# A change to a kernel

A Trainium2 kernel in Tile. Each change is traced through the code before it is run; then its result is given, and at the end why.

## The inputs

From the reference program:

~~~python
D_MODEL = 1024
BATCH = 1
SEQ = 1024
DEPTH = 1
N_MIXERS = 2
POOL_EXPAND = 2
D_POOL = POOL_EXPAND * D_MODEL
POOL_WINDOWS = (2, 4, 8, 16)
N_POOL_GROUPS = len(POOL_WINDOWS)
POOL_GROUP = D_POOL // N_POOL_GROUPS
HEAD_DIM = 64
N_HEADS = D_MODEL // HEAD_DIM
N_KV = 4
HPG = N_HEADS // N_KV
D_ATT = N_HEADS * HEAD_DIM
D_KV = N_KV * HEAD_DIM
N_BRANCH = 3
CMP_BLOCK = 32
CMP_STRIDE = 16
CMP_HIDDEN = 4 * HEAD_DIM
SEL_BLOCK = 64
SEL_TOPN = 8
WINDOW = 256
Q_BLOCK = 64
NSA_SPLITS = (D_ATT, D_KV, D_KV, D_KV, D_KV, D_KV, D_KV, D_ATT, N_BRANCH * N_HEADS)
NSA_VALUE_SLOTS = (2, 4, 6)
D_NSA_IN = sum(NSA_SPLITS)
N_POOL_LAYERS = (DEPTH + N_MIXERS - 1) // N_MIXERS
N_NSA_LAYERS = DEPTH // N_MIXERS
DN_ALPHA = (2.0 * DEPTH) ** 0.25
DN_BETA = (8.0 * DEPTH) ** -0.25
LN_EPS = 1e-5
NEG_INF = -1e30
FORCE_SCORE = 1e9
DEPTH_2 = 2
GRID_W = 64
CTX_LEN = 256
N_HEADS_2 = D_MODEL // HEAD_DIM
A_KV_HEADS = 4
A_GROUPS = N_HEADS_2 // A_KV_HEADS
A_WINDOW = 128
A_BLOCK = 128
def setup_inputs(seed=0):
    out = dict(first_inputs(seed))
    for name, value in second_inputs(seed + 1).items():
        if name != "x":
            out[name + "_2"] = value
    return out
def setup_inputs(seed=0):
    import zlib
    import numpy as np
    out = dict(_drawn_inputs(seed))
    spreads = {}
    factors = {'ln_b': 2.734,
     'pool_scale': 79.561,
     'b_ada_2': 8.0,
     'a_sink_2': 44.691,
     'b_rel_bias_2': 4.474,
     'ctx_2': 2.864}
    for name, (base, spread) in spreads.items():
        noise = np.random.default_rng([zlib.crc32(name.encode()), seed]).standard_normal(out[name].shape)
        drawn = base * np.exp(spread * noise) if base else spread * noise
        out[name] = __import__('jax').numpy.asarray(drawn.astype(out[name].dtype))
    for name, factor in factors.items():
        out[name] = (out[name] * factor).astype(out[name].dtype)
    return out
~~~

## The kernel

This version passes the check below. Parts that the changes do not touch are left out, as marked.

~~~python
# ... lines 1 to 5 stand in the diff
from concourse import mybir
F32 = mybir.dt.float32
F32R = mybir.dt.float32r
AF = mybir.ActivationFunctionType
OP = mybir.AluOpType
PSUM = bass.MemoryType.PSUM
DRAM = bass.MemoryType.DRAM
P = 128
D = 1024
S = 1024
C = 256
KT = D // P
HD = 64
H = 16
KV = 4
# ... lines 21 to 24 left out
NEG = -1e30
HALO = 16
BT_LEN = 489
# ... lines 28 to 33 stand in the diff
MIX = 3
PUMP_A = 6
PUMP_B = 8
RATE = 1.3
GROUPS = ((0, 3), (3, 6), (6, 8))
R_GA, R_BA, R_GATEA, R_SCA, R_SHCA, R_GATECA, R_GB, R_BB, R_GATEB, R_GCB, R_BCB = range(11)
def f32(ap):
    return ap.bitcast(F32)
def pump(gen, n):
# ... lines 43 to 48 stand in the diff
def mix(a, b, n):
    live = [a, b]
    while live:
        for g, k in ((a, n), (b, 1)):
            for _ in range(k):
                if g in live and next(g, StopIteration) is StopIteration:
                    live.remove(g)
        yield
def drive(main, fill, rate):
    due = 0.0
    for _ in main:
        due += rate
        while due >= 1.0:
# ... lines 62 to 67 stand in the diff
        self.dbg = dbg or {}
    def pool(self, stack, name, bufs=1, space=None, side=None):
        kw = {} if space is None else {"space": space}
        if side:
            kw["side"] = side
        return stack.enter_context(
            self.tc.tile_pool(name=name, bufs=bufs, reuse_waits="tile", **kw)
        )
    def bank(self, tag):
        return self.ps.tile([P, 512], F32, name=tag, tag=tag, bufs=2 if tag == "pt" else 1)
    def banks(self):
        return self.ps.tile([P, D], F32, name="s", tag="s", bufs=2)
    def mm(self, out, lhsT, rhs, start, stop):
        self.nc.tensor.matmul(out, lhsT, rhs, start=start, stop=stop)
# ... lines 82 to 87 stand in the diff
        bufs, raw_bufs = (4, W_RAW) if pool is self.wp else (2, CW_RAW)
        raw = pool.tile([P, 512], F32, name="w_raw", tag="wr", bufs=raw_bufs)
        nc.sync.dma_start(raw, src)
        hi = pool.tile([P, 512], F32R, name="w_hi", tag="wh", bufs=bufs)
        lo = pool.tile([P, 512], F32R, name="w_lo", tag="wl", bufs=bufs)
        self.split(hi, lo, raw, next(self.lo_eng))
        return hi, lo
    def mm3(self, outs, wh, wl, first, last):
        for ps, xh, _ in outs:
            self.mm(ps, wh, xh, first, False)
        for ps, _, xl in outs:
            self.mm(ps, wh, xl, False, False)
        for ps, xh, _ in outs:
            self.mm(ps, wl, xh, False, last)
    def proj(self, w, outs, nk=KT, pool=None):
# ... lines 103 to 110 left out
    def u_slices(self, c0, c1):
        c, sl = c0 // 512, slice(c0 % 512, (c1 - 1) % 512 + 1)
        return (lambda kt: self.UH[c][:, kt, sl]), (lambda kt: self.UL[c][:, kt, sl])
    def proj_seq(self, w, psum_tile, done):
        ws = [self.load_w(w[:, h * 512:(h + 1) * 512]) for h in range(2)]
        for c in range(2):
            ps = psum_tile()
            xh, xl = self.u_slices(c * 512, (c + 1) * 512)
            for kt in range(KT):
# ... lines 120 to 130 stand in the diff
        nc = self.nc
        for b in range(2):
            pt = self.bank("pt").rearrange("p (j q) -> p j q", j=4)
            for j in range(4):
                k = 4 * b + j
                nc.tensor.transpose(pt[:, j, :], src[:, k * P:(k + 1) * P], self.ident)
            hi = hi_of(b)
            nc.scalar.copy(hi, pt)
            nc.vector.tensor_tensor(lo_of(b), pt, f32(hi), op=OP.subtract)
    def moments(self, r):
        nc, sm = self.nc, self.small
        st = sm.tile([P, 2, 6], F32, name="bn_st", tag="bn_st")
        for b in range(2):
            nc.vector.bn_stats(st[:, b, :], r[:, b * 512:(b + 1) * 512])
        mv = sm.tile([P, 4], F32, name="bn_mv", tag="bn_mv")
        nc.vector.bn_aggr(mv[:, 0:2], st)
        nc.vector.tensor_scalar(mv[:, 2:3], mv[:, 1:2], EPS, None, op0=OP.add)
        nc.gpsimd.tensor_tensor(mv[:, 2:3], mv[:, 2:3], self.mhalf, op=OP.pow)
        nc.vector.scalar_tensor_tensor(mv[:, 3:4], mv[:, 0:1], -1.0, mv[:, 2:3], op0=OP.mult, op1=OP.mult)
        return mv
    def affine(self, out, x, mv, g, b):
        nc = self.nc
        nc.vector.scalar_tensor_tensor(out, x, mv[:, 0:1], g, op0=OP.subtract, op1=OP.mult)
# ... lines 154 to 162 stand in the diff
            sl = slice(c * 512, (c + 1) * 512)
            self.affine(y[:, sl], x[:, sl], mv, g[:, sl], b[:, sl])
        tok = slice(t % 4 * P, (t % 4 + 1) * P)
        self.transpose_split(y, lambda b: self.UH[t // 4][:, 4 * b:4 * b + 4, tok],
                             lambda b: self.UL[t // 4][:, 4 * b:4 * b + 4, tok])
    def silu2(self, out, z):
        nc = self.nc
        nc.scalar.activation(out, z, AF.Tanh, scale=0.5)
        nc.vector.scalar_tensor_tensor(out, out, 1.0, z, op0=OP.add, op1=OP.mult)
    def setup(self):
        nc, io, ctx = self.nc, self.io, self.ctx
        cp = self.cp = self.pool(ctx, "const")
        self.small = self.pool(ctx, "small", 4)
        self.wp = self.pool(ctx, "w", 4)
        self.ps = self.pool(ctx, "ps", space=PSUM)
# ... lines 178 to 184 left out
        self.negsink = cp.tile([P, H], F32, name="negsink")
# ... lines 186 to 198 left out
        self.rows = d.tile([11, D], F32, name="rows")
        self.x1s = d.tile([S, D], F32, name="x1s")
        self.hs = d.tile([S, D], F32, name="hs")
        self.kca = d.tile([KV, P, 768], F32, name="kca")
        self.kcb = d.tile([H, P, 768], F32, name="kcb")
        self.gsp = d.tile([16, P, S], F32, name="gsp")
        self.osp = d.tile([2, 2, KT - 1, P, S], F32, name="osp")
# ... lines 206 to 209 left out
        nc, io = self.nc, self.io
        mul = lambda o, x, y: nc.gpsimd.tensor_tensor(o, x, y, op=OP.mult)
        add = lambda o, x, y: nc.gpsimd.tensor_tensor(o, x, y, op=OP.add)
# ... lines 213 to 221 left out
        for part in parts:
# ... lines 223 to 266 left out
        nc, io = self.nc, self.io
        for kt in range(KT):
# ... lines 269 to 275 left out
        ps = [t[:, 0:512], t[:, 512:1024]]
# ... lines 277 to 279 left out
        ps, outs = self.both()
# ... lines 281 to 288 left out
        ps, outs = self.both()
# ... lines 290 to 296 left out
        cur, step = u, 1
        bufs = []
# ... lines 299 to 316 left out
    def pool_group(self, g, pp):
        nc, io = self.nc, self.io
# ... lines 319 to 322 left out
        for ct in range(4):
            while len(zs) < min(ct + 2, 4):
                zs.append((yield from self.pool_z(g, len(zs), pp)))
            ps, _ = self.both()
            outs = [(ps[c], (lambda kt, c=c: ms[kt][0][:, c * 512:(c + 1) * 512]),
                     (lambda kt, c=c: ms[kt][1][:, c * 512:(c + 1) * 512])) for c in range(2)]
            yield from self.proj(io["w_grp"][g * 4 + ct], outs, nk=4)
            col = g * 4 + ct
            for c in range(2):
# ... lines 332 to 338 stand in the diff
                acc[0, t1 - 1], acc[1, t1 - 1] = self.bank("pj"), self.bank("o")
                pair = [self.banks() for _ in range(2)]
                acc.update({(c, t0 + i): pair[i][:, c * 512:(c + 1) * 512] for c in range(2) for i in range(2)})
            else:
                pair = self.banks()
# ... lines 344 to 350 stand in the diff
                    for t in [t for b, t in acc if b == c]:
                        o = acc[c, t]
                        gh, gl = g[t - t0]
                        self.mm(o, gh, wh, kt == 0, False)
                        self.mm(o, gh, wl, False, False)
# ... lines 356 to 389 stand in the diff
        half = lambda name: [sp.tile([P, 4, C], F32R, name=f"{name}{b}", tag="s") for b in range(2)]
        def turned(x, h, l, t):
            cols = slice(t * P, (t + 1) * P)
            self.transpose_split(x, lambda b: h[b][:, :, cols], lambda b: l[b][:, :, cols])
        sc, sh = (self.row(sp, self.rows[i], f"ctx_row{i}", tag="s") for i in (R_SCA, R_SHCA))
# ... lines 395 to 437 left out
        for hp in range(KT):
            if hp % 2 == 0:
                kc = sp.tile([P, 768], F32R, name="kc", tag="kc", bufs=1)
# ... lines 441 to 493 left out
        gate = self.row(sp, self.rows[R_GATECA], "ctx_gate", tag="s")
# ... lines 495 to 521 left out
    def dup_keys(self, hi, lo, src, e):
        nc = self.nc
        a, b = e * HD, (1 - e) * HD
        nc.scalar.copy(hi[a:a + HD, :], src[a:a + HD, :])
        nc.scalar.copy(hi[b:b + HD, :], src[a:a + HD, :])
        nc.vector.tensor_tensor(lo[a:a + HD, :], src[a:a + HD, :], f32(hi[a:a + HD, :]), op=OP.subtract)
        nc.vector.tensor_tensor(lo[b:b + HD, :], src[a:a + HD, :], f32(hi[a:a + HD, :]), op=OP.subtract)
    def values(self, ws, x_of, ps):
        for part, w in enumerate(ws):
            self.values_part(part, w, x_of, ps)
            yield
    def values_part(self, part, w, x_of, ps):
        hi, lo = w
        for kt in (2 * part, 2 * part + 1):
            sl = slice((kt % 2) * 256, (kt % 2 + 1) * 256)
            xh, xl = x_of(kt)
            self.mm(ps, xh, hi[:, sl], kt == 0, False)
            self.mm(ps, xh, lo[:, sl], False, False)
            self.mm(ps, xl, hi[:, sl], False, kt == KT - 1)
# ... lines 541 to 555 stand in the diff
        W = (b1 - b0) * P
        n = W + C
        s = self.banks()
# ... lines 559 to 567 left out
        self.mm(cx, q, kc[:, C:2 * C], False, True)
        sp = lp.tile([P, 642], F32, name="sp", tag="sp", bufs=self.sp_bufs)
        m = n
        if init is not None:
            nc.gpsimd.tensor_copy(sp[:, n:n + 1], init)
            m += 1
# ... lines 574 to 581 stand in the diff
    def attend(self, weights, v_of, lp):
        nc = self.nc
        (w0, o0), (w1, o1) = weights
        at = [{k: i for i, k in enumerate(o)} for o in (o0, o1)]
        both = [k for k in o0 if k in at[1]]
        single = [(0, k) for k in o0 if k not in at[1]] + [(1, k) for k in o1 if k not in at[0]]
        jobs = [(k, 0, 2) for k in both] + [(k, j, j + 1) for j, k in single]
        banks, cols = [[]], 0
        for job in jobs:
            w = (job[2] - job[1]) * P
            if cols + w > 512:
                banks.append([])
# ... lines 594 to 601 stand in the diff
            for k, j0, j1 in bank:
                for j in range(j0, j1):
                    src = (w0, w1)[j][:, at[j][k] * P:(at[j][k] + 1) * P]
                    nc.tensor.transpose(pt[:, c + (j - j0) * P:c + (j - j0 + 1) * P], src, self.ident)
                spans.append((k, j0, j1, c))
                c += (j1 - j0) * P
# ... lines 608 to 621 stand in the diff
    def a_unit(self, hp, i, qs, kh, kl, kc, vt, ot, lp):
        nc = self.nc
# ... lines 624 to 633 stand in the diff
            nc.vector.tensor_tensor(
                ov[j * HD:(j + 1) * HD, 2 * i:2 * i + 2],
                o[0:HD, j * P:(j + 1) * P].rearrange("p (r s c) -> p r s c", r=2, s=8),
                tmp[:, j * P:(j + 1) * P].rearrange("p (r s c) -> p r s c", r=2, s=8), op=OP.add)
    def gate_o(self, o, sg, last, halves):
        self.nc.gpsimd.tensor_tensor(o, o, sg, op=OP.mult)
        if last:
# ... lines 641 to 654 stand in the diff
            for c in range(2):
# ... lines 656 to 729 stand in the diff
                xh, xl = self.u_slices(t * P, (t + 1) * P)
                pump(self.values(ws, lambda kt: (xh(kt), xl(kt)), x), 99)
# ... lines 732 to 768 stand in the diff
        nc, io = self.nc, self.io
        OH, OL = self.UH, self.UL
        self.up = self.up2
        self.new_u()
        rows, xs = [], {}
        def load(kt, t0, t1):
            if kt == 3:
                for s in range(t0, t1):
                    xs[s] = lp.tile([P, D], F32, name="res", tag="ln", bufs=6)
# ... lines 778 to 781 left out
            tok = lambda t: (slice(None), kt, slice(t % 4 * P, (t % 4 + 1) * P))
            return [(OH[t // 4][tok(t)], OL[t // 4][tok(t)]) for t in range(t0, t1)]
        def evacuate(s, c, acc):
            sl = slice(c * 512, (c + 1) * 512)
            y = lp.tile([P, 512], F32, name="y", tag="y", bufs=1)
            nc.vector.tensor_tensor(y, acc, rows[0][:, sl], op=OP.mult)
# ... lines 788 to 796 stand in the diff
        q, kh, kl = hb
        e_int, e_edge = em
        st = self.small.tile([P, 6], F32, name="ast", tag="ast")
        w = []
        for j in range(2):
            s = 2 * u + j
# ... lines 803 to 824 stand in the diff
        def stage_parts(p):
            t = stg[p] = {n: le.tile([P, S], F32, name=f"{n}_st", tag="stg", bufs=2) for n in ("q", "k")}
            def done(n, c, x):
                nc.scalar.activation(t[n][:, c * 512:(c + 1) * 512], x, AF.Copy, scale=0.125 if n == "q" else 1.0)
            return done
        def stage_job(p, tile_of):
            done = stage_parts(p)
# ... lines 832 to 835 left out
            kc = le.tile([P, 768], F32R, name="kc", tag="kc", bufs=2)
# ... lines 837 to 861 left out
        def g_job(p):
            gg[p] = []
            def done(c, x):
                sg = lp.tile([P, 512], F32, name="sg", tag="sg", bufs=2)
                self.silu2(sg, x)
                gg[p].append(sg)
            yield from self.proj_seq(io["b_g"][p], pj, done)
        def v_tiles(ch):
            t = [le.tile([P, 8, 2, P], F32R, name="vt", tag="vt", bufs=3) for _ in range(2)]
            for i in range(2):
                vv[2 * ch + i] = t[i]
        def v_job(ch, tile_of, strips=range(8)):
# ... lines 874 to 884 left out
        done = stage_parts(0)
        v_tiles(0)
        for c in range(2):
            sl = slice(c * 512, (c + 1) * 512)
            for n in ("q", "k"):
                x = wide()
                pump(self.proj(io[f"b_{n}"][0], [(x,) + self.u_slices(c * 512, (c + 1) * 512)]), 99)
# ... lines 892 to 897 stand in the diff
                jobs.append(stage_job(p + 1, pj))
            jobs.append(g_job(p))
            if p % 2 and p < 7:
                v_tiles((p + 1) // 2)
                jobs.append(v_job((p + 1) // 2, pj))
            fill = chain(*jobs)
            ot = lp.tile([P, S], F32, name="ot", tag="ot", bufs=2)
            per = PUMP_B + 6 if p % 2 and p < 7 else PUMP_B
            last = p == KT - 1
            for e in range(2):
                for u in range(4):
                    if e and u == 0:
                        while 2 * p + 1 not in heads:
                            next(fill)
# ... lines 912 to 918 stand in the diff
                        while len(gg[p]) <= c:
                            next(fill)
                        part = ot[:, c * 512:(c + 1) * 512]
                        self.gate_o(part, gg[p][c], last, [(c, lambda t: t, part)])
            for _ in fill:
                pass
# ... lines 925 to 931 stand in the diff
        rows = [lp.tile([P, D], F32, name=f"row{i}", tag="rows", bufs=3) for i in range(3)]
        xs = {s: new_x() for s in range(3)}
        W = []
        for kt in range(KT):
            wh = lp.tile([P, D], F32R, name="bo_hi", tag="bo", bufs=16)
            wl = lp.tile([P, D], F32R, name="bo_lo", tag="bo", bufs=16)
            raw = lp.tile([P, D], F32, name="bo_raw", tag="raw", bufs=2)
# ... lines 939 to 945 left out
        for t, src in zip(rows, (self.rows[R_GATEB], io["lng"][1], io["lnb"][1])):
            nc.sync.dma_start(t, src.partition_broadcast(P))
        def step(s, c, kt, acc):
            sl, tok = slice(c * 512, (c + 1) * 512), slice(s % 4 * P, (s % 4 + 1) * P)
            (wh, wl), oh, ol = W[kt], self.UH[s // 4][:, kt, tok], self.UL[s // 4][:, kt, tok]
            self.mm(acc, oh, wh[:, sl], kt == 0, False)
            self.mm(acc, oh, wl[:, sl], False, False)
            self.mm(acc, ol, wh[:, sl], False, kt == KT - 1)
# ... lines 954 to 958 left out
        def finish(s):
            x = xs.pop(s)
            mv = self.moments(x)
            out = self.strip_rows(io["out"], s)
            for c in range(2):
                sl = slice(c * 512, (c + 1) * 512)
                self.affine(x[:, sl], x[:, sl], mv, rows[1][:, sl], rows[2][:, sl])
            nc.sync.dma_start(out, x)
# ... lines 967 to 969 left out
        for kt in range(KT):
# ... lines 971 to 976 left out
        for s in range(3, 8):
# ... lines 978 to 985 left out
            finish(s)
    def run(self):
        nc, io = self.nc, self.io
        self.lo_eng = itertools.cycle((nc.gpsimd, nc.vector)[:LO_N])
        self.setup()
        u1 = ExitStack()
# ... lines 992 to 1002 stand in the diff
            self.new_u()
            self.early = [self.load_w(io["w_in"][0, :, h * 512:(h + 1) * 512]) for h in range(2)]
# ... lines 1005 to 1026 stand in the diff
            nc.sync.dma_start(ap, getattr(self, name))
def pack_cm(w):
    k, n = w.shape
    return w.reshape(k // P, P, n // P, P).transpose(2, 1, 0, 3).reshape(n // P, P, k)
def pack_tm(w):
    k, n = w.shape
# ... lines 1033 to 1039 left out
    out["cos"] = np.tile(np.cos(ang), (4, 1)).astype(np.float32)
# ... lines 1041 to 1048 left out
    rows = np.where((r >= rs) & (r < rs + 8), 0.0, NEG)[:, None, None, :, None]
# ... lines 1050 to 1052 left out
    rows = np.broadcast_to(rows, (16, 8, 2, 16, 8)).reshape(P, 256)
# ... lines 1054 to 1061 left out
    bias = np.pad(i["b_rel_bias_2"][0].reshape(H, 465), ((0, 0), (8 * 31, 8 * 31)))
# ... lines 1063 to 1083 left out
def build(nc, arrays, out_ap, dbg=None):
    io = {n: nc.dram_tensor(f"in_{n}", a.shape, F32, kind="ExternalInput").ap() for n, a in arrays.items()}
# ... lines 1086 to 1099 left out
~~~

## The check

Each version is built for the chip and then run in the instruction-level simulator with its race detector on. The run must end, and the outputs must be finite and agree with the reference within bounds. A version can fail by a data race, a semaphore race, a deadlock, NaN or inf, wrong values, a read of memory that it has not written, or a refusal by the build. The simulator fills memory that was never written with NaN and refuses most reads of bytes that still belong to an earlier tile. Tile gives a tile its slot at its first write; tiles of one tag take their slots in the order in which the code first writes them, while other ready work may be reordered; a deadlock over slots is found when the kernel is built.

## Change 1, to the kernel above

~~~diff
--- before.py
+++ after.py
@@ -1,5 +1,6 @@
 import itertools
 from contextlib import ExitStack
+from functools import partial
 import numpy as np
 import concourse.bass as bass
 import concourse.tile as tile
@@ -28,6 +29,11 @@
 S_SLOTS = 9
 H_SLOTS = 6
 LO_N = 2
+UNITS_A = 7
+HOLD = 0
+LAG = 0
+X_AT = 10
+G_IN = 4
 W_RAW = 3
 CW_RAW = 1
 Z_SLOTS = 2
@@ -43,6 +49,12 @@
     for _ in range(n):
         if next(gen, StopIteration) is StopIteration:
             return
+def pump_to(gen, value):
+    try:
+        gen.send(value)
+    except StopIteration:
+        return
+    raise RuntimeError("a second value is asked for")
 def chain(*gens):
     for g in gens:
         yield from g
@@ -62,6 +74,81 @@
             due -= 1.0
             if next(fill, StopIteration) is StopIteration:
                 rate = due = 0.0
+def softmaxes(a, b):
+    for g in (a, b):
+        next(g)
+    yield
+    next(a)
+    yield
+    next(b)
+    yield
+    out = []
+    for g in (a, b):
+        try:
+            next(g)
+        except StopIteration as e:
+            out.append(e.value)
+    return out
+class Filler:
+    def __init__(self, kern):
+        self.k, self.jobs, self.stages = kern, [], []
+        self.due, self.hold = 0.0, False
+        self.gen = self.steps()
+    def fetch(self):
+        if self.jobs and self.jobs[0][0] is not None:
+            self.raws = [self.k.fetch_w(self.jobs[0][0][:, h * 512:(h + 1) * 512]) for h in range(2)]
+            self.ws = []
+    def split(self):
+        if self.raws:
+            self.ws.append(self.k.split_w(self.raws.pop(0)))
+    def steps(self):
+        self.raws, self.ws = [], []
+        self.fetch()
+        while self.jobs:
+            while self.raws:
+                self.split()
+            ws, (_, tile_of, done) = self.ws, self.jobs.pop(0)
+            self.fetch()
+            for c in range(2):
+                ps = tile_of()
+                xh, xl = self.k.u_slices(c * 512, (c + 1) * 512)
+                for kt in range(KT):
+                    hi, lo = ws[kt // 4]
+                    sl = slice((kt % 4) * P, (kt % 4 + 1) * P)
+                    self.k.mm3([(ps, xh(kt), xl(kt))], hi[:, sl], lo[:, sl], kt == 0, kt == KT - 1)
+                    if c and kt in (1, 4):
+                        self.stages.append(self.split)
+                    yield 1
+                first, *rest = done(c, ps)
+                first()
+                self.stages += rest
+                yield 0
+    def step(self):
+        r = next(self.gen, None)
+        if r is None:
+            return False
+        self.due -= r
+        self.hold = not r
+        return True
+    def stage(self):
+        if self.stages:
+            self.stages.pop(0)()
+    def run(self, share):
+        self.due += share
+        if HOLD and self.hold:
+            self.hold = False
+        else:
+            self.hold = False
+            while self.due >= 0.5 and not self.hold and self.step():
+                pass
+        for _ in range(1 + (len(self.stages) > 4)):
+            self.stage()
+    def until(self, ready):
+        while not ready():
+            if self.stages:
+                self.stage()
+            elif not self.step():
+                raise RuntimeError("the filling work ended")
 class Kernel:
     def __init__(self, ctx, tc, io, dbg=None):
         self.ctx, self.tc, self.nc, self.io = ctx, tc, tc.nc, io
@@ -82,6 +169,14 @@
     def split(self, hi, lo, src, lo_eng):
         self.nc.scalar.copy(hi, src)
         lo_eng.tensor_tensor(lo, src, f32(hi), op=OP.subtract)
+    def fetch_w(self, src):
+        raw = self.wp.tile([P, 512], F32, name="w_raw", tag="wr", bufs=W_RAW)
+        self.nc.sync.dma_start(raw, src)
+        return raw
+    def split_w(self, raw):
+        hi, lo = (self.wp.tile([P, 512], F32R, name=n, tag=t, bufs=4) for n, t in (("w_hi", "wh"), ("w_lo", "wl")))
+        self.split(hi, lo, raw, next(self.lo_eng))
+        return hi, lo
     def load_w(self, src, pool=None):
         nc = self.nc
         pool = pool or self.wp
@@ -120,11 +215,15 @@
                 hi, lo = ws[kt // 4]
                 sl = slice((kt % 4) * P, (kt % 4 + 1) * P)
                 self.mm3([(ps, xh(kt), xl(kt))], hi[:, sl], lo[:, sl], kt == 0, kt == KT - 1)
-                yield
+                yield 1
             done(c, ps)
-            yield
-    def row(self, pool, src, name, **kw):
+            yield 0
+    def after(self, t, src):
+        self.nc.gpsimd.tensor_copy(t[:, 0:1], src[:, 0:1])
+    def row(self, pool, src, name, after=None, **kw):
         t = pool.tile([P, D], F32, name=name, **kw)
+        if after is not None:
+            self.after(t, after)
         self.nc.sync.dma_start(t, src.partition_broadcast(P))
         return t
     def transpose_split(self, src, hi_of, lo_of):
@@ -154,9 +253,11 @@
         nc.vector.scalar_tensor_tensor(out, out, mv[:, 2:3], b, op0=OP.mult, op1=OP.add)
     def affine_late(self, x, mv, g, b):
         nc = self.nc
-        nc.scalar.activation(x, x, AF.Identity, bias=mv[:, 3:4], scale=mv[:, 2:3])
-        nc.gpsimd.tensor_tensor(x, x, g, op=OP.mult)
-        nc.gpsimd.tensor_tensor(x, x, b, op=OP.add)
+        for c in range(2):
+            sl = slice(c * 512, (c + 1) * 512)
+            nc.scalar.activation(x[:, sl], x[:, sl], AF.Identity, bias=mv[:, 3:4], scale=mv[:, 2:3])
+            nc.gpsimd.tensor_tensor(x[:, sl], x[:, sl], g[:, sl], op=OP.mult)
+            nc.gpsimd.tensor_tensor(x[:, sl], x[:, sl], b[:, sl], op=OP.add)
     def new_tokens(self, t, x, mv, g, b, lp):
         y = lp.tile([P, D], F32, name="y_tok", tag="yt", bufs=2)
         for c in range(2):
@@ -332,7 +433,8 @@
                 z = zs[ct][:, c * 512:(c + 1) * 512]
                 nc.vector.scalar_tensor_tensor(z, ps[c], self.hscale[:, col:col + 1], z, op0=OP.mult, op1=OP.mult)
             nc.sync.dma_start(self.gsp[col], zs[ct])
-    def out_groups(self, nk, load, weights, xs, evacuate, finish):
+    def out_groups(self, nk, load, weights, xs, evacuate, finish, late):
+        todo = []
         for t0, t1 in GROUPS:
             acc = {}
             if t1 - t0 == 3:
@@ -344,7 +446,10 @@
                 acc[0, t0], acc[1, t0] = pair[:, 0:512], pair[:, 512:1024]
                 acc[0, t0 + 1], acc[1, t0 + 1] = self.bank("pj"), self.bank("o")
             acc = dict(sorted(acc.items(), key=lambda kv: kv[0][0]))
+            n = len(todo)
             for kt in range(nk):
+                while todo and n - len(todo) < (kt - LAG) * n / (nk - LAG - 1):
+                    todo.pop(0)()
                 g = load(kt, t0, t1)
                 for c in range(2):
                     wh, wl = self.load_w(weights[kt, :, c * 512:(c + 1) * 512])
@@ -356,34 +461,41 @@
                         self.mm(o, gl, wh, False, kt == nk - 1)
             for (c, t), o in acc.items():
                 evacuate(t, c, o)
-            for t, mv in [(t, self.moments(xs[t])) for t in range(t0, t1)]:
-                finish(t, mv, xs.pop(t))
-    def pool_out(self, lp):
+            while todo:
+                todo.pop(0)()
+            done = [(t, self.moments(xs[t]), xs.pop(t)) for t in range(t0, t1)]
+            todo = [partial(f, *args) for f in (finish, late) for args in done]
+        for _ in range(t1 - t0):
+            todo.pop(0)()
+        return lambda: [f() for f in todo]
+    def pool_out(self, lp, late):
         nc, io = self.nc, self.io
         self.new_u()
         rows, xs = [], {}
         def load(kt, t0, t1):
             n = (t1 - t0) * P
-            g = lp.tile([P, 384], F32, name="g_in", tag="g", bufs=6)[:, :n]
+            g = lp.tile([P, 384], F32, name="g_in", tag="g", bufs=G_IN)[:, :n]
             nc.sync.dma_start(g, self.gsp[kt, :, t0 * P:t1 * P])
             gs = lp.tile([P, 2, 384], F32R, name="gs", tag="gs", bufs=4)
             self.split(gs[:, 0, :n], gs[:, 1, :n], g, nc.vector)
-            if kt == 8:
+            if kt == X_AT:
                 for t in range(t0, t1):
                     xs[t] = lp.tile([P, D], F32, name="x_tok", tag="ln", bufs=6)
+                    self.after(xs[t], f32(gs[:, 1, :]))
                     nc.sync.dma_start(xs[t], io["x"][t * P:(t + 1) * P, :])
                 if not rows:
-                    rows.extend(self.row(lp, src, f"row{i}", tag="rows", bufs=4) for i, src in enumerate(
+                    rows.extend(self.row(late, src, f"row{i}", after=f32(gs[:, 1, :]), tag="rows", bufs=4) for i, src in enumerate(
                         (io["lng"][2], io["lnb"][2], self.rows[R_GA], self.rows[R_BA])))
             return [(gs[:, 0, i * P:(i + 1) * P], gs[:, 1, i * P:(i + 1) * P]) for i in range(t1 - t0)]
         def evacuate(t, c, acc):
             x = xs[t][:, c * 512:(c + 1) * 512]
             nc.vector.scalar_tensor_tensor(x, x, ALPHA1, acc, op0=OP.mult, op1=OP.add)
         def finish(t, mv, x):
-            self.new_tokens(t, x, mv, rows[2], rows[3], lp)
+            self.new_tokens(t, x, mv, rows[2], rows[3], late)
+        def store(t, mv, x):
             self.affine_late(x, mv, rows[0], rows[1])
             nc.sync.dma_start(self.x1s[t * P:(t + 1) * P, :], x)
-        self.out_groups(16, load, io["w_out"], xs, evacuate, finish)
+        return self.out_groups(16, load, io["w_out"], xs, evacuate, finish, store)
     def ctx_path(self, sp, cw):
         nc, io = self.nc, self.io
         small = self.small
@@ -541,15 +653,15 @@
     def rope(self, c, ps, out, rp):
         nc = self.nc
         sl = slice(c * 512, (c + 1) * 512)
-        x = rp.tile([P, 512], F32, name="rp_x", tag="rp")
-        nc.scalar.copy(x, ps)
-        xs = rp.tile([P, 512], F32, name="rp_s", tag="rp")
-        for qd in range(4):
-            o = (qd ^ 1) * 32
-            nc.sync.dma_start(xs[o:o + 32, :], x[qd * 32:(qd + 1) * 32, :])
-        nc.vector.tensor_tensor(out, ps, self.cos[:, sl], op=OP.mult)
-        nc.gpsimd.tensor_tensor(xs, xs, self.sin[:, sl], op=OP.mult)
-        nc.gpsimd.tensor_tensor(out, out, xs, op=OP.add)
+        x, xs = (rp.tile([P, 512], F32, name=n, tag="rp", bufs=3) for n in ("rp_x", "rp_s"))
+        def first():
+            nc.scalar.copy(x, ps)
+            for qd in range(4):
+                o = (qd ^ 1) * 32
+                nc.sync.dma_start(xs[o:o + 32, :], x[qd * 32:(qd + 1) * 32, :])
+            nc.vector.tensor_tensor(out, ps, self.cos[:, sl], op=OP.mult)
+        return [first, lambda: nc.gpsimd.tensor_tensor(xs, xs, self.sin[:, sl], op=OP.mult),
+                lambda: nc.gpsimd.tensor_tensor(out, out, xs, op=OP.add)]
     def scores(self, q, blocks, kc, kh, kl, mask, ctx_first, init, st, j, lp, scale):
         nc = self.nc
         b0, b1 = blocks
@@ -574,8 +686,10 @@
         nc.vector.tensor_tensor_reduce(sp[:, 0:n], both, mask, scale=-scale,
                                        scalar=3e38 if init is None else init, op0=OP.add, op1=OP.min,
                                        accum_out=st[:, j:j + 1])
+        yield
         nc.scalar.activation(sp[:, 0:m], sp[:, 0:m], AF.Exp, bias=st[:, j:j + 1], scale=-1.0,
                              accum_out=st[:, 2 + j:3 + j])
+        yield
         nc.vector.reciprocal(st[:, 4 + j:5 + j], st[:, 2 + j:3 + j])
         nc.gpsimd.tensor_scalar(sp[:, 0:n], sp[:, 0:n], st[:, 4 + j:5 + j], 0.5, op0=OP.mult, op1=OP.mult)
         return sp, order
@@ -594,8 +708,7 @@
                 cols = 0
             banks[-1].append(job)
             cols += w
-        parts = []
-        for bank in banks:
+        def turn(bank):
             pt = self.bank("pt")
             c = 0
             spans = []
@@ -608,14 +721,20 @@
             hl = lp.tile([P, 2, 512], F32R, name="pt_hl", tag="pth", bufs=self.pth_bufs)
             nc.scalar.copy(hl[:, 0, 0:c], pt[:, 0:c])
             nc.vector.tensor_tensor(hl[:, 1, 0:c], pt[:, 0:c], f32(hl[:, 0, 0:c]), op=OP.subtract)
-            parts += [(k, j0, j1, hl, c0) for k, j0, j1, c0 in spans]
+            return [(k, j0, j1, hl, c0) for k, j0, j1, c0 in spans]
+        parts = [turn(bank) for bank in banks[0:2]]
+        yield
+        parts += [turn(bank) for bank in banks[2:]]
         o = self.bank("o")[:, 0:256]
-        for i, (k, j0, j1, hl, c0) in enumerate(parts):
-            v = v_of(k)
-            out = o[:, j0 * P:j1 * P]
-            w = (j1 - j0) * P
-            self.mm(out, v, hl[:, 0, c0:c0 + w], i == 0, False)
-            self.mm(out, v, hl[:, 1, c0:c0 + w], False, i == len(parts) - 1)
+        for b, part in enumerate(parts):
+            if b == 2:
+                yield
+            for i, (k, j0, j1, hl, c0) in enumerate(part):
+                v = v_of(k)
+                out = o[:, j0 * P:j1 * P]
+                w = (j1 - j0) * P
+                self.mm(out, v, hl[:, 0, c0:c0 + w], b == 0 and i == 0, False)
+                self.mm(out, v, hl[:, 1, c0:c0 + w], False, b == len(parts) - 1 and i == len(part) - 1)
         tmp = self.small.tile([HD, 256], F32, name="otmp", tag="otmp", bufs=2)
         nc.scalar.copy(tmp, o[HD:P, :])
         return o, tmp
@@ -624,10 +743,12 @@
         blocks = (max(0, i - 1), min(7, i + 1) + 1)
         mask = self.mask7 if i == 7 else self.maska[:, 128:] if i == 0 else self.maska
         st = self.small.tile([P, 6], F32, name="ast", tag="ast")
-        w = [self.scores(qs[j][:, i * P:(i + 1) * P], blocks, kc, kh, kl, mask, False,
-                         self.negsink[:, 2 * hp + j:2 * hp + j + 1], st, j, lp, 0.125) for j in range(2)]
+        w = yield from softmaxes(*[
+            self.scores(qs[i // 4][j][:, i % 4 * P:(i % 4 + 1) * P], blocks, kc, kh, kl, mask, False,
+                        self.negsink[:, 2 * hp + j:2 * hp + j + 1], st, j, lp, 0.125) for j in range(2)])
+        yield
         kvj = hp // 2
-        o, tmp = self.attend(w, lambda k: vt[:, k[1], kvj, :] if k[0] == "l"
+        o, tmp = yield from self.attend(w, lambda k: vt[:, k[1], kvj, :] if k[0] == "l"
                              else kc[:, 512 + k[1] * P:512 + (k[1] + 1) * P], lp)
         ov = ot.rearrange("p (s r c) -> p r s c", s=8, r=16)
         for j in range(2):
@@ -641,14 +762,13 @@
             for c, view, src in halves:
                 self.split(view(self.UH[c][:, KT - 1, :]), view(self.UL[c][:, KT - 1, :]), src, self.nc.vector)
     def spill_o(self, layer, hp, ot, lp):
-        nc = self.nc
-        for c in range(2):
+        def part(c):
             sl = slice(c * 512, (c + 1) * 512)
-            hi = lp.tile([P, 512], F32R, name="o_hi", tag="og", bufs=2)
-            lo = lp.tile([P, 512], F32R, name="o_lo", tag="og", bufs=2)
-            self.split(hi, lo, ot[:, sl], nc.gpsimd)
-            nc.sync.dma_start(self.osp[layer, 0, hp][:, sl], f32(hi))
-            nc.sync.dma_start(self.osp[layer, 1, hp][:, sl], f32(lo))
+            hi, lo = (lp.tile([P, 512], F32R, name=n, tag="og", bufs=2) for n in ("o_hi", "o_lo"))
+            self.split(hi, lo, ot[:, sl], self.nc.gpsimd)
+            for e, x in enumerate((hi, lo)):
+                self.nc.sync.dma_start(self.osp[layer, e, hp][:, sl], f32(x))
+        return [partial(part, c) for c in range(2)]
     def load_o(self, layer):
         self.new_u()
         for a, b in ((0, 3), (3, 6), (6, 7)):
@@ -656,74 +776,63 @@
                 for e, u in enumerate((self.UH, self.UL)):
                     self.nc.sync.dma_start(f32(u[c])[:, a:b, :], self.osp[layer, e, a:b, :, c * 512:(c + 1) * 512]
                                            .rearrange("k p s -> p k s"))
-    def layer_a(self, lp, le):
+    def layer_a(self, le):
         nc, io = self.nc, self.io
         self.pth_bufs, self.sp_bufs = 3, 4
         self.cos = le.tile([P, S], F32, name="cos", tag="cos")
         self.sin = le.tile([P, S], F32, name="sin", tag="sin")
-        self.maska = lp.tile([P, 640], F32, name="maska", tag="maska")
-        self.mask7 = lp.tile([P, 512], F32, name="mask7", tag="mask7")
-        for t in ("cos", "sin", "maska", "mask7"):
+        for t in ("cos", "sin"):
             nc.sync.dma_start(getattr(self, t), io[t])
-        vt = lp.tile([P, 8, KV, P], F32R, name="vt", tag="vt")
+        vt = le.tile([P, 8, KV, P], F32R, name="vt", tag="vt")
         pj = lambda: self.bank("pj")
         wide = lambda: self.banks()[:, 0:512]
         kr, kcs, kk = {}, {}, {}
-        def k_job(t, tile_of):
-            r = le.tile([P, S], F32, name="k_r", tag="kr", bufs=1)
-            yield from self.proj_seq(io["a_k"][t], tile_of,
-                                     lambda c, x: self.rope(c, x, r[:, c * 512:(c + 1) * 512], lp_rp))
-            kr[t] = r
+        def k_done(t):
+            kr[t] = le.tile([P, S], F32, name="k_r", tag="kr", bufs=1)
+            return lambda c, x: self.rope(c, x, kr[t][:, c * 512:(c + 1) * 512], le)
         def kv_parts(j):
-            kh = le.tile([P, S], F32R, name="kh", tag="k", bufs=4)
-            kl = le.tile([P, S], F32R, name="kl", tag="k", bufs=4)
-            kc = lp.tile([P, 768], F32R, name="kc", tag="kc", bufs=2)
-            nc.sync.dma_start(f32(kc), self.kca[j])
-            kk[j] = (kh, kl, kc)
-            def part(c):
-                sl = slice(c * 512, (c + 1) * 512)
-                self.dup_keys(kh[:, sl], kl[:, sl], kr[j // 2][:, sl], j % 2)
-            return part
-        def kv_job(j):
-            part = kv_parts(j)
-            for c in range(2):
-                part(c)
-                yield
-        def q_parts(hp):
-            q = [le.tile([P, S], F32R, name=f"q{e}", tag="q", bufs=4) for e in range(2)]
-            qq[hp] = q
+            pool = lp if j % 2 else le
+            kk[j] = kh, kl = [pool.tile([P, S], F32R, name=n, tag="k", bufs=2) for n in ("kh", "kl")]
+            return [partial(self.dup_keys, kh[:, sl], kl[:, sl], kr[j // 2][:, sl], j % 2)
+                    for sl in (slice(c * 512, (c + 1) * 512) for c in range(2))]
+        def load_kc(j):
+            kk[j] += [lp.tile([P, 768], F32R, name="kc", tag="kc", bufs=2)]
+            nc.sync.dma_start(f32(kk[j][2]), self.kca[j])
+        def q_done(hp):
+            pool = lp if hp % 2 else le
+            qq[hp] = q = [[pool.tile([P, 512], F32R, name=f"q{e}", tag="q", bufs=4) for e in range(2)] for c in range(2)]
+            ready[hp] = []
+            def halves(r, c, e):
+                a, b = e * HD, (1 - e) * HD
+                self.split(q[c][e][a:a + HD, :], q[c][e][b:b + HD, :], r[a:a + HD, :], nc.gpsimd)
+                if e:
+                    ready[hp].append(c)
             def done(c, x):
                 r = le.tile([P, 512], F32, name="q_r", tag="rp", bufs=3)
-                self.rope(c, x, r, lp_rp)
-                sl = slice(c * 512, (c + 1) * 512)
-                for e in range(2):
-                    a, b = e * HD, (1 - e) * HD
-                    self.split(q[e][a:a + HD, sl], q[e][b:b + HD, sl], r[a:a + HD, :], nc.gpsimd)
+                return self.rope(c, x, r, le) + [partial(halves, r, c, e) for e in range(2)]
             return done
-        def q_job(hp, tile_of):
-            yield from self.proj_seq(io["a_q"][hp], tile_of, q_parts(hp))
-        def g_job(hp):
+        def g_done(hp):
             gg[hp] = []
             def done(c, x):
-                sg = lp.tile([P, 512], F32, name="sg", tag="sg", bufs=2)
-                self.silu2(sg, x)
-                gg[hp].append(sg)
-            yield from self.proj_seq(io["a_g"][hp], pj, done)
-        class RP:
-            tile = staticmethod(lambda shape, dt, name, tag: le.tile(shape, dt, name=name, tag=tag, bufs=3))
-        lp_rp = RP
-        qq, gg = {}, {}
-        kr[0] = le.tile([P, S], F32, name="k_r", tag="kr", bufs=1)
-        kv, qd = kv_parts(0), q_parts(0)
+                def silu():
+                    sg = lp.tile([P, 512], F32, name="sg", tag="sg", bufs=2)
+                    self.silu2(sg, x)
+                    gg[hp].append(sg)
+                return [silu]
+            return done
+        qq, gg, ready = {}, {}, {}
+        run = lambda stages: [f() for f in stages]
+        kd = k_done(0)
+        kv, qd = kv_parts(0), q_done(0)
         for c in range(2):
             u = self.u_slices(c * 512, (c + 1) * 512)
             x = wide()
             pump(self.proj(io["a_k"][0], [(x,) + u]), 99)
-            self.rope(c, x, kr[0][:, c * 512:(c + 1) * 512], lp_rp)
-            kv(c)
+            run(kd(c, x))
+            kv[c]()
             x = wide()
             pump(self.proj(io["a_q"][0], [(x,) + u]), 99)
-            qd(c, x)
+            run(qd(c, x))
             ws = [self.load_w(io["a_v"][:, h * 512:(h + 1) * 512]) for h in range(4)]
             for t in range(4 * c, 4 * c + 4):
                 x = wide()[:, :C]
@@ -732,37 +841,75 @@
                 src = x.rearrange("p (j d) -> p j d", j=KV)
                 nc.scalar.copy(vt[:, t, :, 0:HD], src)
                 nc.vector.tensor_tensor(vt[:, t, :, HD:P], src, f32(vt[:, t, :, 0:HD]), op=OP.subtract)
+        lp = yield
+        self.maska = lp.tile([P, 640], F32, name="maska", tag="maska")
+        self.mask7 = lp.tile([P, 512], F32, name="mask7", tag="mask7")
+        for t in ("maska", "mask7"):
+            nc.sync.dma_start(getattr(self, t), io[t])
+        load_kc(0)
+        later = {}
+        def lazily(f, n, c, x):
+            if c == 0:
+                later[f] = f(n)
+            return later[f](c, x)
+        jobs = []
         for hp in range(KT):
-            jobs = [g_job(hp)]
+            jobs.append([(io["a_g"][hp], pj, g_done(hp))])
             if hp + 1 < KT:
-                jobs.append(q_job(hp + 1, pj))
+                jobs[hp].append((io["a_q"][hp + 1], pj, partial(lazily, q_done, hp + 1)))
             if hp == 2:
-                jobs.append(k_job(1, pj))
-            if hp % 2 and hp < 7:
-                jobs.append(kv_job((hp + 1) // 2))
-            fill = chain(*jobs)
-            ot = lp.tile([P, S], F32, name="ot", tag="ot", bufs=2)
-            kh, kl, kc = kk[hp // 2]
-            last = hp == KT - 1
-            for i in range(8):
-                self.a_unit(hp, i, qq[hp], kh, kl, kc, vt, ot, lp)
-                pump(fill, PUMP_A if hp != 2 else PUMP_A + 3)
+                jobs[hp].append((io["a_k"][1], pj, partial(lazily, k_done, 1)))
+        fill = Filler(self)
+        fill.jobs = sum(jobs, [])
+        ots = {}
+        def start(hp, i):
+            if i == 0:
+                ots[hp] = lp.tile([P, S], F32, name="ot", tag="ot", bufs=2)
+            if hp:
+                fill.until(lambda: len(ready.get(hp, ())) > i // 4 and len(kk.get(hp // 2, ())) == 3)
+            return self.a_unit(hp, i, qq[hp], *kk[hp // 2], vt, ots[hp], lp)
+        def gate(hp, i, last):
+            c, ot = i // 4, ots[hp]
+            fill.until(lambda: len(gg[hp]) > c)
+            r0 = 2 * i if last and c else 8 * c
+            r1 = 2 * i + 2
+            v = lambda t: t.rearrange("p (s r c) -> p r s c", s=8, r=16)[:, r0:r1]
+            self.gate_o(v(ot), gg[hp][c].rearrange("p (r s c) -> p r s c", r=8, s=8)[:, r0 - 8 * c:r1 - 8 * c], last,
+                        [(h, lambda t: t.rearrange("p (s r c) -> p r s c", s=4, r=16)[:, r0:r1],
+                          v(ot)[:, :, 4 * h:4 * h + 4]) for h in range(2)])
+        units = [(hp, i) for hp in range(KT) for i in range(8)]
+        E = mybir.EngineType
+        with self.tc.manual_schedule(engines={E.PE, E.Activation, E.DVE, E.Pool}):
+            live = [start(*u) for u in units[:2]]
+            pump(live[0], 4)
+            pump(live[1], 2)
+            for n, (hp, i) in enumerate(units):
+                last = hp == KT - 1
+                if i == 0:
+                    if hp % 2 and hp < 7:
+                        fill.stages += kv_parts((hp + 1) // 2)
+                        fill.stages.append(partial(load_kc, (hp + 1) // 2))
+                    share = 16 * len(jobs[hp]) / 3 / (3 if last else UNITS_A)
+                live.append(start(*units[n + 2]) if n + 2 < len(units) else iter(()))
+                pump(live[0], 1)
+                pump(live[1], 1)
+                fill.run(share)
+                pump(live[0], 1)
+                pump(live[1], 1)
+                fill.run(share)
+                pump(live[2], 1)
+                fill.run(share)
+                pump(live[2], 1)
+                pump(live.pop(0), 9)
                 if last and i == 3:
+                    fill.until(lambda: len(gg[hp]) == 2 and not fill.stages)
                     self.load_o(0)
-                if i == 3 or i == 7 or (last and i > 3):
-                    c = i // 4
-                    while len(gg[hp]) <= c:
-                        next(fill)
-                    r0 = 2 * i if last and c else 8 * c
-                    r1 = 2 * i + 2
-                    v = lambda t: t.rearrange("p (s r c) -> p r s c", s=8, r=16)[:, r0:r1]
-                    self.gate_o(v(ot), gg[hp][c].rearrange("p (r s c) -> p r s c", r=8, s=8)[:, r0 - 8 * c:r1 - 8 * c], last,
-                                [(h, lambda t: t.rearrange("p (s r c) -> p r s c", s=4, r=16)[:, r0:r1],
-                                  v(ot)[:, :, 4 * h:4 * h + 4]) for h in range(2)])
-            for _ in fill:
-                pass
-            if not last:
-                self.spill_o(0, hp, ot, lp)
+                if last and i >= 3:
+                    gate(hp, i, last)
+                elif i == 3 or i == 7:
+                    fill.stages.append(partial(gate, hp, i, last))
+                if i == 7 and not last:
+                    fill.stages += self.spill_o(0, hp, ots[hp], lp)
     def strip_rows(self, t, s):
         return t.rearrange("(r s c) d -> s r c d", r=16, s=8)[s]
     def out_a(self, lp):
@@ -788,9 +935,10 @@
             nc.vector.scalar_tensor_tensor(xs[s][:, sl], xs[s][:, sl], ALPHA2, y, op0=OP.mult, op1=OP.add)
         def finish(s, mv, x):
             self.new_tokens(s, x, mv, rows[3], rows[4], lp)
+        def store(s, mv, x):
             self.affine_late(x, mv, rows[1], rows[2])
             nc.sync.dma_start(self.hs[s * P:(s + 1) * P, :], x)
-        self.out_groups(KT, load, io["a_out"], xs, evacuate, finish)
+        return self.out_groups(KT, load, io["a_out"], xs, evacuate, finish, store)
     def b_unit(self, h, u, hb, em, kc, vt, ot, lp):
         nc = self.nc
         e = h % 2
@@ -803,22 +951,25 @@
             mask = e_edge[:, 2 * P:] if s == 0 else e_edge[:, 0:4 * P] if s == 7 else e_int
             w.append(self.scores(q[:, s * P:(s + 1) * P], (max(0, s - 1), min(7, s + 1) + 1), kc, kh, kl, mask,
                                  s == 0, None, st, j, lp, 1.0))
-        o, tmp = self.attend(w, lambda k: vt[:, k[1], e, :] if k[0] == "l"
+        w = yield from softmaxes(*w)
+        yield
+        o, tmp = yield from self.attend(w, lambda k: vt[:, k[1], e, :] if k[0] == "l"
                              else kc[:, 512 + k[1] * P:512 + (k[1] + 1) * P], lp)
         nc.vector.tensor_tensor(ot[e * HD:(e + 1) * HD, u * 256:(u + 1) * 256], o[0:HD, :], tmp, op=OP.add)
-    def layer_b(self, lp, le):
+    def layer_b(self, le):
         nc, io = self.nc, self.io
         self.pth_bufs, self.sp_bufs = 3, 4
         hb, ems = [], []
         maskb = le.tile([P, 640], F32, name="maskb", tag="maskb")
         nc.sync.dma_start(maskb, io["maskb"])
-        for e in range(2):
-            hb.append([(lp if e else le).tile([P, S], F32R, name=f"{n}{e}", tag=f"{n}{e}") for n in ("q", "kh", "kl")])
-            em = [(lp if e else le).tile([P, 640], F32, name=f"e_int{e}", tag=f"e_int{e}"),
-                  (lp if e else le).tile([P, 768], F32, name=f"e_edge{e}", tag=f"e_edge{e}")]
+        def operands(e, pool):
+            hb.append([pool.tile([P, S], F32R, name=f"{n}{e}", tag=f"{n}{e}") for n in ("q", "kh", "kl")])
+            em = [pool.tile([P, 640], F32, name=f"e_int{e}", tag=f"e_int{e}"),
+                  pool.tile([P, 768], F32, name=f"e_edge{e}", tag=f"e_edge{e}")]
             nc.vector.memset(em[0][:, 384:640], 0.0)
             nc.vector.memset(em[1][:, 256:512], 0.0)
             ems.append(em)
+        operands(0, le)
         pj = lambda: self.bank("pj")
         wide = lambda: self.banks()[:, 0:512]
         stg, gg, vv, heads = {}, {}, {}, {}
@@ -892,6 +1043,8 @@
                 done(n, c, x)
             head_part(0, sl)
             pump(v_job(0, wide, range(4 * c, 4 * c + 4)), 99)
+        lp = yield
+        operands(1, lp)
         for p in range(KT):
             jobs = [head_job(2 * p + 1)]
             if p + 1 < KT:
@@ -912,7 +1065,7 @@
                         if last:
                             pump(fill, 99)
                             self.load_o(1)
-                    self.b_unit(2 * p + e, u, hb[e], ems[e], heads[2 * p + e], vv[p], ot, lp)
+                    pump(self.b_unit(2 * p + e, u, hb[e], ems[e], heads[2 * p + e], vv[p], ot, lp), 9)
                     pump(fill, per)
                     if e and u % 2:
                         c = u // 2
@@ -925,7 +1078,8 @@
             if p + 1 < KT:
                 pump(head_job(2 * p + 2), 9)
             if not last:
-                self.spill_o(1, p, ot, lp)
+                for f in self.spill_o(1, p, ot, lp):
+                    f()
     def out_b(self, lp):
         nc, io = self.nc, self.io
         new_x = lambda: lp.tile([P, D], F32, name="res", tag="ln", bufs=4)
@@ -992,11 +1146,9 @@
         self.up = self.pool(u1, "u1", side="right")
         self.early = []
         with ExitStack() as st:
-            self.pw = self.pool(st, "p_w")
-            pp = self.pool(st, "p_p")
-            sp = self.pool(st, "p_s", S_SLOTS)
-            cw = self.pool(st, "p_cw")
-            self.pm = self.pool(st, "p_m")
+            sp = self.pool(st, "p_s", S_SLOTS, side="right")
+            cw = self.pool(st, "p_cw", side="right")
+            self.pm = self.pool(st, "p_m", side="right")
             self.vecs = self.pm.tile([P, 96], F32, name="vecs")
             nc.sync.dma_start(self.vecs, io["vecs"])
             self.mods = self.pm.tile([P, 88], F32, name="mods")
@@ -1005,22 +1157,31 @@
             self.load_x(sp)
             late = chain(self.ada(0, (2,), sp), self.ada(1, range(3), sp))
             fill = chain(self.ada(0, (0, 1), sp), mix(self.ctx_path(sp, cw), late, MIX))
-            for g in range(4):
-                drive(self.pool_group(g, pp), fill, RATE)
+            with ExitStack() as gr:
+                self.pw = self.pool(gr, "p_w")
+                pp = self.pool(gr, "p_p")
+                for g in range(4):
+                    drive(self.pool_group(g, pp), fill, RATE)
             for _ in fill:
                 pass
+        a = ExitStack()
         with ExitStack() as st:
-            self.pool_out(self.pool(st, "sb_pool_out"))
+            late = self.pool_out(self.pool(st, "sb_pool_out"), self.pool(st, "sb_pool_out_late"))
+            layer = self.layer_a(self.pool(a, "sb_a_early", side="right"))
+            next(layer)
+            late()
+        with a:
+            pump_to(layer, self.pool(a, "sb_a"))
+        self.up2 = self.pool(self.ctx, "u2")
+        b = ExitStack()
         with ExitStack() as st:
-            le = self.pool(st, "sb_a_early", side="right")
-            self.layer_a(self.pool(st, "sb_a"), le)
-        self.up2 = self.pool(self.ctx, "u2")
-        with ExitStack() as st:
-            self.out_a(self.pool(st, "sb_out_a"))
-        u1.close()
-        with ExitStack() as st:
-            le = self.pool(st, "sb_b_early", side="right")
-            self.layer_b(self.pool(st, "sb_b"), le)
+            late = self.out_a(self.pool(st, "sb_out_a"))
+            u1.close()
+            layer = self.layer_b(self.pool(b, "sb_b_early", side="right"))
+            next(layer)
+            late()
+        with b:
+            pump_to(layer, self.pool(b, "sb_b"))
         with ExitStack() as st:
             self.out_b(self.pool(st, "sb_out_b", side="right"))
         for name, ap in self.dbg.items():
~~~

### Trace

1. Hunks in order.
- Constants (`UNITS_A = 7`, `HOLD = 0`, `G_IN = 4`), `pump_to`, `softmaxes` and `Filler`.
- `fetch_w`/`split_w`: tags `wr`, `wh`, `wl`.
- `row` gains `after`, a one-column Pool write ahead of the DMA. `affine_late` works by halves.
- `out_groups` defers `finish` and `late`; `pool_out` uses a second pool.
- `rope` becomes three stages on tag `rp` with 3 slots.
- `scores` and `attend` become generators over banks `s`, `pt` and `o`.
- `spill_o` returns parts on tag `og`.
- `layer_a` is rebuilt under `manual_schedule` for PE, Activation, DVE and Pool. `q` has 4 slots per pool, `k` 2 per pool, `sg` 2, `ot` 2.
- `layer_b` becomes a generator; `run` moves pools and sides.

2. Does `after` read anything unwritten? `self.after(xs[t], f32(gs[:, 1, :]))` copies column 0 of the low half. `self.split(gs[:, 0, :n], gs[:, 1, :n], ...)` wrote it just before, and n is at least 256. The DMA then overwrites all of `xs[t]`. Both operands are SBUF, which Pool may use. Closed.

3. Does the deferred work in `out_groups` lose a strip? Group 0 leaves 6 jobs: three `finish`, then three `late`. Group 1 drains them over its kt loop, and `while todo` after its evacuation empties the rest. After group 2 (two strips) 4 jobs exist; two `finish` run and the returned lambda runs two stores. `late()` is called while both pools are still open, so every strip is stored.

4. Do the generator counts fit? `softmaxes` yields three times, `a_unit` once and `attend` once, plus once more if there is a third bank. `pump(live[0], 4)` carries unit 0 up to the head of `attend`, and `pump(live[1], 2)` leaves unit 1 before its second exponential. In the loop `pump(live[1], 1)` twice completes its softmax, and `pump(live.pop(0), 9)` finishes unit n. At the second `pump(live[2], 1)` at most units n+1 and n+2 still need `sp` tiles, 4 in all, which equals `sp_bufs`. This fits.

5. Do the PSUM accumulation flags survive the split in `attend`? Start is `b == 0 and i == 0`, and stop is the last item of the last bank. One `first_mm` clears the bits of the bank, and later column ranges overwrite where the bits are clear, as the Trainium skill's PSUM page states. All units take `o` in code order, so there is one group at a time. Closed.

6. `kv_parts` reads `kr[j // 2]` eagerly. At hp 3, j = 2 needs `kr[1]`, made when the k job reaches c = 0. That job is the seventh in the list, with its first half complete at step 104. Shares through hp 2 reach 128, so the tile exists. `kk[j] = kh, kl = [...]` keeps a list, and `load_kc` extends it to three. Closed.

7. The pace of `Filler` is counted next. `share = 16 * len(jobs[hp]) / 3 / UNITS_A` is added three times per unit over 8 units, so one hp adds 16 × len × 8/7 steps. `due` is never reset, and `fill.jobs = sum(jobs, [])` gives the filler every job at once. Job counts are 2, 2, 3, 2, ... The demanded totals are 36.6 after hp 0, 73.1 after hp 1 and 128 after hp 2, while the jobs of those hp hold 32, 64 and 112 steps. The lead thus grows: 4.6, 9.1, 16. Does any slot bound this lead?

8. Tag `sg` has `bufs=2`, with two tiles per hp. `g_done` returns `[silu]`, so `first()` emits it immediately; it does not pass through `stages`. The tile for (hp+1, c=1) reuses the slot of (hp, c=1). That slot's last reader is `gate(hp, 7)`, which is appended to `stages` only after unit (hp, 7) has been pumped to its end.

9. The first close case is (3, 1). Its job, g3, is the eighth and ends at step 128. The total reaches 128 at the last run of unit (2,7), so the done part falls in the first run of (3,0). `gate(2, 7)` is already queued and a stage is popped after the steps of that run. Unit (2,7)'s `nc.scalar.copy(tmp, ...)` already stands ahead of the Tanh on Activation. This case need not block.

10. The next case is (4, 1). Jobs through g4 are g0 q1 g1 q2 g2 q3 k1 g3 q4 g4: ten jobs, 160 steps. From 128, hp 3 adds 32/21 = 1.524 per run; 21 runs, the end of unit (3,6), give 160. A `yield 0` only postpones work to the next run, and the previous one, at step 152, is about five runs back. `until` steps lower `due` and cannot slow the total. At the first run of unit (3,7), `due` is about 1.52, so the generator resumes, calls `done(1, ps)` and emits `silu`.

11. What is still unissued there? Unit (3,7) is `live[0]`, pumped once and only through its first `turn` calls. Its o matmuls, the Activation copy into `tmp` and the DVE add into `ot` come at later pumps. The Tanh writes the new `sg`, so it needs the slot of sg(3,1). That slot is freed by `gate(3, 7)`, which reads `ot` from unit (3,7), which needs the `tmp` copy on Activation. That copy is emitted behind the Tanh.

12. Could another order escape? The block names `E.Activation` in `manual_schedule`, whose body is not printed; its name and its engine set indicate that code order is kept on those queues. The Trainium skill gives Activation a strict FIFO queue, so the `tmp` copy cannot pass the Tanh. Without the manual order the copy could be moved up. With it the cycle is Tanh, slot, gate, `ot`, copy, Tanh. The lead grows further: silu for (5,1) is due after 192 steps, around unit (4,6).

13. Remaining places. `q` of hp+2 reuses a half whose units are already issued at these leads. Pools on the right side open and close last-in first-out, with `u1.close()` coming before `sb_b_early`. The space total cannot be formed from the printed lines.

14. Weighing: the `sg` cycle follows from the printed share and slot count, and is met at hp 3 of layer a. The rest closed. The forecast is a slot deadlock found when the kernel is built; the one doubt is how strictly the manual schedule holds the order.

Verdict before the run: it deadlocks (chance of passing: 33 in 100).

### Result

The version deadlocked.

~~~text
DeadlockException: Deadlock detected!
Tile UH0_13323 (needed by I-13327, InstDMACopy from kernel.py::777) is waiting for a slot of tag 'UH0' (without tag= or offset=, a tile's tag is its name) of pool 'u1' (bufs=1); all of that tag's slots are held by UH0_5940.
Tile UL0_13325 (needed by I-13328, InstDMACopy from kernel.py::777) is waiting for a slot of tag 'UL0' (without tag= or offset=, a tile's tag is its name) of pool 'u1' (bufs=1); all of that tag's slots are held by UL0_5942.
Tile UH1_13324 (needed by I-13329, InstDMACopy from kernel.py::777) is waiting for a slot of tag 'UH1' (without tag= or offset=, a tile's tag is its name) of pool 'u1' (bufs=1); all of that tag's slots are held by UH1_5941.
Tile UL1_13326 (needed by I-13330, InstDMACopy from kernel.py::777) is waiting for a slot of tag 'UL1' (without tag= or offset=, a tile's tag is its name) of pool 'u1' (bufs=1); all of that tag's slots are held by UL1_5943.
Tile w_raw_11420 (needed by I-11421, InstDMACopy from kernel.py::174) is waiting for a slot of tag 'wr' of pool 'w' (bufs=3); all of that tag's slots are held by w_raw_11131, w_raw_11133, w_raw_11418.
Tile sg_11111 (needed by I-11112, InstActivation from kernel.py::271) is waiting for a slot of tag 'sg' (without tag= or offset=, a tile's tag is its name) of pool 'sb_a' (bufs=2); all of that tag's slots are held by sg_10510, sg_10973.
Tile pj_11135 (needed by I-11136, InstMatmult from kernel.py::168) is waiting for a slot of tag 'pj' (without tag= or offset=, a tile's tag is its name) of pool 'ps' (bufs=1); all of that tag's slots are held by pj_10993.
If the tiles on a line above must be live at the same time, raise bufs= for their tag or give some of them another tag.
  line 1258, in kernel: build(nc, arrays, out)
  line 1248, in build: with ExitStack() as ctx:
~~~

## Trying a fix

Steps 7 to 11 found this. The message's sg_11111 fits sg(4,1), with sg_10510 as sg(3,1) and sg_10973 as sg(4,0); pj, wr and the UH/UL waits queue behind it. A repair can stop the lead accumulating; pacing needs no further slot.

~~~diff
--- before.py
+++ after.py
@@ -890,5 +890,5 @@
                         fill.stages += kv_parts((hp + 1) // 2)
                         fill.stages.append(partial(load_kc, (hp + 1) // 2))
-                    share = 16 * len(jobs[hp]) / 3 / (3 if last else UNITS_A)
+                    share = 16 * len(jobs[hp]) / 3 / (3 if last else 8 if hp else UNITS_A)
                 live.append(start(*units[n + 2]) if n + 2 < len(units) else iter(()))
                 pump(live[0], 1)
~~~

The lead stays near 4.6 steps after hp 0, so the Tanh of sg(4,1) falls near unit (4,2), behind `gate(3, 7)`. That lead still finishes `k_r` before `kv_parts` queues its readers at hp 3. No space is added. The risk is a second fault hidden behind the first: a race, or an order problem in the last hp, in layer b or in the moved pools. Chance of passing: 72 in 100.

The patched version passed the check.

The run confirms that holding the lead near 4.6 steps removes the deadlock, and no other fault showed; the patched version was not run on a chip. It cures the cycle for the check by pacing, and no line enforces the margin. It gives up the head start that grew from hp 1 to hp 6 and keeps `UNITS_A` for hp 0. A third `sg` slot is another place, untested and dearer in SBUF.

## Why change 1 failed

A tile's first write waits for its slot, so the last reader of the slot's old tile must not depend on work emitted behind that write on the same ordered engine. The two `sg` slots stand in the code; that Activation keeps code order here is inferred from the `manual_schedule` line and borne out by the message.

Before the change each hp had its own `fill`, drained by `for _ in fill:` after its eight units, and `gate_o` for i == 7 was emitted at once. No `silu` of the next hp could be emitted ahead of it.

On a chip. The build stops while the instructions are being ordered, so no program exists and nothing reaches a chip.

The trace in hindsight. The forecast was right. Steps 8, 10 and 11 decided it, and they hold. Step 12 rested on a guess about the unprinted `manual_schedule`; the deadlock at `sg` supports that order, though its body stays unprinted. The patched version changes only the pace after hp 0, and its pass supports step 7's account of a growing lead.

To carry over. When background work is paced by a share per unit and its jobs run across phase boundaries, sum the share over the phases and compare the lead with the point where a job writes a slot whose last reader is emitted only at the phase's end.
